# A change to a kernel

A Trainium2 kernel in Tile. Each change is traced through the code before it is run; then its result is given, and at the end why.

## The inputs

From the reference program:

~~~python
D_MODEL = 1024
BATCH = 1
SEQ = 2048
DEPTH = 1
HEAD_DIM = 64
A_HEADS = D_MODEL // 128
B_HEADS = D_MODEL // 256
C_HEADS = D_MODEL // 256
A_DIM = A_HEADS * HEAD_DIM
B_DIM = B_HEADS * HEAD_DIM
C_DIM = C_HEADS * HEAD_DIM
D_MIX = A_DIM + B_DIM + C_DIM
IN_SPLITS = (A_DIM, A_DIM, A_DIM, A_HEADS, 2 * B_DIM, B_DIM, B_HEADS, B_HEADS, B_DIM, C_DIM, C_DIM, C_DIM, C_DIM)
IN_WIDTH = 3 * A_DIM + A_HEADS + 4 * B_DIM + 2 * B_HEADS + 4 * C_DIM
Q_BLOCK = 128
MLSTM_CHUNK = 64
HGRN_CHUNK = 16
MLSTM_CONV = 4
FFN_CONV = 3
D_FF = ((8 * D_MODEL // 3 + 255) // 256) * 256
EPS = 1e-6
kernel_name = "hymba_fox_mlstm_hgrn2_trunk"
_drawn_inputs = setup_inputs
def setup_inputs(seed: int = 0) -> dict:
    key = jax.random.key(seed)
    ks = jax.random.split(key, 16)
    f32 = jnp.float32
    nrm = lambda k, shape, s: jax.random.normal(k, shape, f32) * s
    gate_offsets = jnp.concatenate([
        jnp.zeros((3 * A_DIM,), f32), jnp.linspace(1.0, 4.0, A_HEADS, dtype=f32),
        jnp.zeros((3 * B_DIM + B_HEADS,), f32), jnp.linspace(3.0, 6.0, B_HEADS, dtype=f32),
        jnp.zeros((B_DIM + 4 * C_DIM,), f32)])
    return {
        "x": nrm(ks[0], (BATCH, SEQ, D_MODEL), 1.0),
        "lb_logits": nrm(ks[1], (DEPTH, C_DIM), 0.5),
        "norm_mix_g": 1.0 + nrm(ks[2], (DEPTH, D_MODEL), 0.02),
        "w_in": nrm(ks[3], (DEPTH, D_MODEL, IN_WIDTH), D_MODEL ** -0.5),
        "b_in": nrm(ks[4], (DEPTH, IN_WIDTH), 0.02) + gate_offsets,
        "a_q_g": 1.0 + nrm(ks[5], (DEPTH, HEAD_DIM), 0.02),
        "a_k_g": 1.0 + nrm(ks[6], (DEPTH, HEAD_DIM), 0.02),
        "b_conv_w": nrm(ks[7], (DEPTH, MLSTM_CONV, 2 * B_DIM), MLSTM_CONV ** -0.5),
        "out_g": 1.0 + nrm(ks[8], (DEPTH, D_MIX), 0.02),
        "w_out": nrm(ks[9], (DEPTH, D_MIX, D_MODEL), D_MIX ** -0.5),
        "norm_ffn_g": 1.0 + nrm(ks[10], (DEPTH, D_MODEL), 0.02),
        "w_up": nrm(ks[11], (DEPTH, D_MODEL, 2 * D_FF), D_MODEL ** -0.5),
        "ffn_conv_w": nrm(ks[12], (DEPTH, FFN_CONV, 2 * D_FF), FFN_CONV ** -0.5),
        "ffn_conv_b": nrm(ks[13], (DEPTH, 2 * D_FF), 0.02),
        "w_down": nrm(ks[14], (DEPTH, D_FF, D_MODEL), D_FF ** -0.5),
    }
def setup_inputs(seed=0):
    import zlib
    import numpy as np
    out = dict(_drawn_inputs(seed))
    spreads = {}
    factors = {'a_q_g': 5.271, 'a_k_g': 5.204, 'out_g': 4.353, 'norm_ffn_g': 4.767, 'ffn_conv_b': 4.729}
    for name, (base, spread) in spreads.items():
        noise = np.random.default_rng([zlib.crc32(name.encode()), seed]).standard_normal(out[name].shape)
        drawn = base * np.exp(spread * noise) if base else spread * noise
        out[name] = __import__('jax').numpy.asarray(drawn.astype(out[name].dtype))
    for name, factor in factors.items():
        out[name] = (out[name] * factor).astype(out[name].dtype)
    return out
~~~

## The kernel

This version passes the check below. Parts that the changes do not touch are left out, as marked.

~~~python
from contextlib import ExitStack
import numpy as np
import concourse.bass as bass
import concourse.tile as tile
from concourse import mybir
from concourse._compat import with_exitstack
F32 = mybir.dt.float32
F32R = mybir.dt.float32r
BF16 = mybir.dt.bfloat16
U8 = mybir.dt.uint8
I32 = mybir.dt.int32
AF = mybir.ActivationFunctionType
ALU = mybir.AluOpType
AX = mybir.AxisListType
PSUM = bass.MemoryType.PSUM
DRAM = bass.MemoryType.DRAM
P = 128
T = 2048
D = 1024
DT = D // P
HD = 64
AH = 8
BH = 4
CH = 4
DFF = 2816
NP = DFF // P
BLK = 512
NBLK = T // BLK
# ... lines 29 to 37 stand in the diff
    "bo ci cg bv b0 b1 c0 c1 k0 k1 q0 q1 v0 v1",
    "bo ci cg bv b0 b1 c0 c1 v1 v0 k0 q0 k1 q1",
)
OFF_AQ, OFF_AK, OFF_AV, OFF_AF = 0, 512, 1024, 1536
OFF_BQK, OFF_BV, OFF_BI, OFF_BF, OFF_BO = 1544, 2056, 2312, 2316, 2320
OFF_CQ, OFF_CF, OFF_CI, OFF_CG = 2576, 2832, 3088, 3344
def shape_consts():
    i = np.arange(P)
    ident = np.eye(P, dtype=np.float32)
    mnat = np.where(i[None, :] > i[:, None], np.float32(NEG), np.float32(0)).astype(np.float32)
    mtr = np.where(i[None, :] < i[:, None], np.float32(NEG), np.float32(0)).astype(np.float32)
# ... lines 49 to 51 left out
    while h < P:
        m = (s // (2 * h) == t // (2 * h)) & ((s // h) % 2 == 0)
        masks.append(m[:, (i // h) % 2 == 1])
# ... lines 55 to 58 left out
    for h in range(BH):
        sel8[h::BH, h] = 1.0
        sel2[h, h // 2, (h % 2) * HD : (h % 2 + 1) * HD] = 1.0
    return {
        "ident": ident,
        "mnat": mnat,
        "mtr": mtr,
# ... lines 66 to 68 left out
    }
class K:
    def __init__(self, ctx, tc, a, out):
        self.ctx, self.tc, self.nc, self.a, self.out = ctx, tc, tc.nc, a, out
        self.n = 0
        self.ready = {}
    def nm(self, s):
        self.n += 1
        return f"{s}_{self.n}"
    def t(self, pool, shape, dt=F32, tag=None, bufs=None):
# ... lines 79 to 84 stand in the diff
    h = k.t(pool, shp, tag=tag + "h")
    u = k.t(pool, shp, tag=tag + "u")
    nc.vector.tensor_scalar(out=ms, in0=ss, scalar1=1.0 / n, scalar2=EPS * epsf, op0=ALU.mult, op1=ALU.add)
    nc.vector.tensor_scalar(out=h, in0=ss, scalar1=-0.5 / n, scalar2=-0.5 * EPS * epsf, op0=ALU.mult, op1=ALU.add)
    nc.vector.tensor_scalar(
# ... lines 90 to 101 stand in the diff
    xn = k.t(pool, [P, D], tag="xn")
    nc.scalar.activation(xn, x, AF.Square, accum_out=ss)
    rstd = k.t(pool, [P, 1], tag="nrs")
    rms_scale(k, pool, rstd, ss, D, 1.0, "n")
    nc.vector.scalar_tensor_tensor(xn, x, rstd, gb, op0=ALU.mult, op1=ALU.mult)
    to_T(k, psum, ptag, xn, hi, lo, tok)
def norms_to_T(k, pool, psum, ptag, xs, gb, hi, lo, tok):
    nc = k.nc
    n = len(xs)
    ss = k.t(pool, [P, 4], tag="nss")[:, 0:n]
    for i, x in enumerate(xs):
        t = tok + i * P
        nc.scalar.activation(
            lo[:, :, t : t + P], x.rearrange("p (a t) -> p a t", t=P), AF.Square, accum_out=ss[:, i : i + 1]
        )
    rstd = k.t(pool, [P, 4], tag="nrs")[:, 0:n]
    rms_scale(k, pool, rstd, ss, D, 1.0, f"n{n}")
    for i, x in enumerate(xs):
        nc.vector.scalar_tensor_tensor(x, x, rstd[:, i : i + 1], gb, op0=ALU.mult, op1=ALU.mult)
        to_T(k, psum, ptag, x, hi, lo, tok + i * P)
def to_T(k, psum, ptag, xn, hi, lo, tok):
    nc = k.nc
    for q in range(2):
        ps = k.t(psum, [P, 4, P], tag=ptag, bufs=2)
        for j in range(4):
            dt = 4 * q + j
            nc.tensor.transpose(ps[:, j, :], xn[:, dt * P : (dt + 1) * P], k.ident)
        h = hi[:, 4 * q : 4 * q + 4, tok : tok + P]
        nc.scalar.activation(h, ps, AF.Copy)
        nc.vector.tensor_tensor(lo[:, 4 * q : 4 * q + 4, tok : tok + P], ps, h.bitcast(F32), op=ALU.subtract)
def load_split(k, wp, src, tag="w", n=2):
    nc = k.nc
    width = src.shape[1]
    hi = k.t(wp, [P, DT, width], F32R, tag=tag + "hi")
    lo = k.t(wp, [P, DT, width], F32R, tag=tag + "lo")
    for q in range(0, DT, n):
        raw = k.t(wp, [P, n, width], tag=tag + "raw")
        nc.sync.dma_start(raw, src[q * P : (q + n) * P, :].rearrange("(dt p) c -> p dt c", p=P))
        h = hi[:, q : q + n, :]
        nc.scalar.activation(h, raw, AF.Copy)
        nc.gpsimd.tensor_tensor(lo[:, q : q + n, :], raw, h.bitcast(F32), op=ALU.subtract)
    return hi, lo
def mm3(nc, out, lhs, rhs, n, lsl, rsl):
    for i in range(n):
        for j, (a, b) in enumerate(((0, 0), (0, 1), (1, 0))):
            nc.tensor.matmul(out, lsl(lhs[a], i), rsl(rhs[b], i), start=(i == 0 and j == 0), stop=(i == n - 1 and j == 2))
def z_norm(k, hf, b, pz, psum, xbufs):
    hi = k.t(pz, [P, DT, BLK], F32R, tag="hhi")
    lo = k.t(pz, [P, DT, BLK], F32R, tag="hlo")
    n = 1 if hf == b == 0 else sum(bufs for _, _, bufs in xbufs)
    for t in range(0, 4, n):
        xs = []
        for tt in range(t, t + n):
            t0 = hf * HALF + b * BLK + tt * P
            xp, tag, bufs = xbufs[tt % len(xbufs)]
            x = k.t(xp, [P, D], tag=tag, bufs=bufs)
            k.nc.sync.dma_start(x, k.a["x"][0, t0 : t0 + P, :])
            if t0 == 0:
                k.nc.sync.dma_start(k.gmix, k.a["norm_mix_g"][0:1, :].broadcast_to([P, D]))
            xs.append(x)
        norms_to_T(k, pz, psum, "t", xs, k.gmix, hi, lo, t * P)
    return hi, lo
def z_groups(k, hf, pz, wp, psum, xbufs):
    nc = k.nc
    hts = [z_norm(k, hf, 0, pz, psum, xbufs[0])]
    yield
    w_in, b_in = k.a["w_in"][0], k.a["b_in"][0]
    def nat_mm(ps, w, b, tt):
        mm3(nc, ps, hts[b], w, DT, lambda x, i: x[:, i, tt * P : (tt + 1) * P], lambda x, i: x[:, i, :])
    def ct_group(off, dst, r0, c):
        w = load_split(k, wp, w_in[:, off : off + 256], n=4)
        for b in range(2):
            for ct in range(2):
                ps = k.t(psum, [P, BLK], tag="w")
                mm3(nc, ps, w, hts[b], DT, lambda x, i: x[:, i, ct * P : (ct + 1) * P], lambda x, i: x[:, i, :])
                st = k.t(pz, [P, BLK], tag="z", bufs=3)
                nc.scalar.activation(st, ps, AF.Identity, bias=k.col[:, c + ct : c + ct + 1])
                t0 = hf * HALF + b * BLK
                nc.scalar.dma_start(dst[r0 + ct * P : r0 + (ct + 1) * P, t0 : t0 + BLK], st)
                yield ct == 1
    def nat_group(off, kind, g):
# ... lines 183 to 187 left out
        for b in range(2):
# ... lines 189 to 191 left out
            for tp in range(2):
                t0 = hf * HALF + b * BLK + tp * 2 * P
# ... lines 194 to 220 left out
                elif kind[0] == "v":
                    z4 = z.rearrange("p tt (h d) -> p tt h d", d=HD)
                    for tt in range(2):
# ... lines 224 to 226 left out
                        nc.scalar.activation(v[:, :, 0:64], z4[:, tt], AF.Copy)
                        nc.gpsimd.tensor_tensor(
                            v[:, :, 65:129], z4[:, tt], v[:, :, 0:64].bitcast(F32), op=ALU.subtract
                        )
                        nc.sync.dma_start(
                            k.s_v[t0 + tt * P : t0 + (tt + 1) * P, 4 * g : 4 * g + 4, :], v.bitcast(F32)
                        )
                else:
                    if tp == 0:
                        zs, ss = [], k.t(pz, [P, 16], tag="ss")
                    zs.append((z, qk_squares(k, pz, z, ss[:, 8 * tp : 8 * tp + 8]), t0))
                    if tp == 1:
                        qk_norm_T(k, pz, psum, zs, ss, kind, g)
                if gated and tp == 1:
                    pr = k.t(psum, [36, BLK], tag="w")
                    for tt in range(4):
                        nc.tensor.transpose(pr[:, tt * P : (tt + 1) * P], pg[:, tt, :], k.ident)
                    (gates_a if kind == "va" else gates_b)(k, pz, pr, hf * 2 + b)
                yield tp == 1
    groups = {
# ... lines 247 to 252 left out
        "c0": ct_group(OFF_CQ, k.s_c, 0, 4),
# ... lines 254 to 256 left out
        "q0": nat_group(OFF_AQ, "q", 0),
# ... lines 258 to 261 left out
    order = ORDER[hf].split()
    order = order[:2] * 2 + [g for g in order[2:-2] for _ in range(2)] + order[-2:] * 2
    for n, i in enumerate(order):
        if n == 2:
            hts.append(z_norm(k, hf, 1, pz, psum, xbufs[1]))
        for end in groups[i]:
            if end:
                k.ready[i] = k.ready.get(i, 0) + 1
            yield
            if end:
                break
def qk_squares(k, pz, z, ss):
    nc = k.nc
    hi = k.t(pz, [P, 2, 2 * P], F32R, tag="h", bufs=3)
    sq = hi.bitcast(F32).rearrange("p c (a d) -> p (c a) d", d=HD)
    nc.scalar.activation(sq, z.rearrange("p tt (h d) -> p (tt h) d", d=HD), AF.Square)
    nc.vector.tensor_reduce(ss, sq, axis=AX.X, op=ALU.add)
    return hi
def qk_norm_T(k, pz, psum, zs, ss, kind, g):
    nc = k.nc
    rstd = k.t(pz, [P, 16], tag="rstd")
    rms_scale(k, pz, rstd, ss, HD, 1.0, "h")
    gcol = k.gq if kind == "q" else k.gk
    dhi, dlo = (k.s_qh, k.s_ql) if kind == "q" else (k.s_kh, k.s_kl)
    for n, (z, hi, t0) in enumerate(zs):
        z8 = z.rearrange("p tt (h d) -> p (tt h) d", d=HD)
        r8 = rstd[:, 8 * n : 8 * n + 8].unsqueeze(2).broadcast_to([P, 8, HD])
        nc.gpsimd.tensor_tensor(z8, z8, r8, op=ALU.mult)
        ps = k.t(psum, [P, 2, 2 * P], tag="t", bufs=2)
        for c in range(2):
            for tt in range(2):
                nc.tensor.transpose(
                    ps[:, c, tt * P : (tt + 1) * P],
                    z[:, tt, c * P : (c + 1) * P],
                    k.ident,
                )
        lo = k.t(pz, [P, 2, 2 * P], F32R, tag="l", bufs=2)
# ... lines 299 to 305 stand in the diff
    nc = k.nc
    n = z.shape[0]
    nc.vector.scalar_tensor_tensor(lf, z, -1.0, z, op0=ALU.mult, op1=ALU.max)
    nc.scalar.activation(lf, lf, AF.Tanh, scale=0.5)
    nc.scalar.activation(lf, lf, AF.Ln, scale=0.5, bias=k.half[0:n])
    nc.vector.scalar_tensor_tensor(lf, z, 0.0, lf, op0=ALU.min, op1=ALU.add)
def gates_a(k, pz, pr, blk):
    nc = k.nc
    A = slice(0, AH)
# ... lines 315 to 317 left out
    nc.scalar.activation(z[A], pr[A], AF.Copy)
# ... lines 319 to 322 left out
    nc.vector.scalar_tensor_tensor(fl[A], cs[A], -1.0, fc[A].bitcast(F32), op0=ALU.mult, op1=ALU.subtract)
    bs = slice(blk * BLK, (blk + 1) * BLK)
    nc.sync.dma_start(k.s_fc[:, 0, bs], fc[A].bitcast(F32))
    nc.sync.dma_start(k.s_fc[:, 1, bs], fl[A].bitcast(F32))
def gates_b(k, pz, pr, blk):
    nc = k.nc
    G, F = slice(0, 4), slice(32, 36)
# ... lines 330 to 334 left out
    nc.scalar.activation(z[0:36], pr[0:36], AF.Copy)
# ... lines 336 to 339 left out
    nc.vector.tensor_tensor(aa[G], z[G], bb[G], op=ALU.subtract)
# ... lines 341 to 353 left out
    rows = g(4)
    ah, al, mh, ml = rows.bitcast(F32R)[G], z.bitcast(F32R)[F], lf.bitcast(F32R)[F], bb.bitcast(F32R)[F]
    nc.vector.tensor_copy(ah, aa[G])
    nc.vector.tensor_tensor(al, aa[G], rows[G], op=ALU.subtract)
    w = lf
    nc.vector.tensor_tensor(ch4(w)[G], mp[G].unsqueeze(2).broadcast_to([4, 4, P]), mm4[G], op=ALU.subtract)
    nc.scalar.activation(rows[32:36], w[G], AF.Exp)
    nc.vector.tensor_tensor(aa4[G], aa4[G], mm4[G, :, P - 1 : P].broadcast_to([4, 4, P]), op=ALU.subtract)
    nc.scalar.activation(rows[64:68], aa[G], AF.Exp)
    nc.vector.tensor_tensor(bb[G], bb[G], mm[G], op=ALU.add)
    nc.scalar.activation(rows[96:100], bb[G], AF.Exp, scale=-1.0)
    nc.vector.tensor_copy(mm[F], mm[G])
    nc.vector.tensor_copy(mh, mm[F])
    nc.vector.tensor_tensor(ml, mm[F], lf[F], op=ALU.subtract)
    for i, x in enumerate((rows[G], z[F], lf[F], bb[F], rows[32:36], rows[64:68], rows[96:100])):
        nc.sync.dma_start(k.s_rows[blk, 4 * i : 4 * i + 4], x)
def phase_b(k, blk, pb, psum):
    nc = k.nc
    t0 = blk * BLK
    qk = k.t(pb, [P, 4, BLK], tag="b_qk")
    for ct in range(4):
# ... lines 375 to 385 left out
        nc.scalar.activation(th, y, AF.Tanh, scale=0.5)
# ... lines 387 to 396 left out
    rows = k.t(pb, [72, BLK], F32R, tag="rows")
# ... lines 398 to 401 left out
    pt = k.t(psum, [P, 4, 12], tag="b")
# ... lines 403 to 433 left out
        nc.tensor.matmul(pe, k.identb, k.mtr.unsqueeze(1).broadcast_to([P, 4, P]), start=False, stop=True)
# ... lines 435 to 439 left out
        ps = [k.t(psum, [P, 2, P], tag="b") for _ in range(2)]
# ... lines 441 to 493 left out
    sq = qk[:, 2:4, :].rearrange("p a (n d) -> p (a n) d", d=HD)
    nc.sync.dma_start(gate, k.s_n[t0 : t0 + BLK, 256:512].rearrange("(tt p) c -> p tt c", p=P))
    nc.scalar.activation(gate, gate, AF.Tanh, scale=0.5)
# ... lines 497 to 499 left out
    num = nd16[:, :, 0:64]
    finish_heads(k, pb, num, r, gate, 1.0, t0, 512, sq, sq)
def finish_heads(k, pb, num, r, gate, epsf, t0, col, sq, out):
    nc = k.nc
    nc.scalar.activation(sq, num, AF.Square)
    ss = k.t(pb, [P, 16], tag="f_ss")
    nc.vector.tensor_reduce(ss, sq, axis=AX.X, op=ALU.add)
    if r is not None:
        nc.vector.tensor_tensor(ss, ss, r, op=ALU.mult)
        nc.vector.tensor_tensor(ss, ss, r, op=ALU.mult)
# ... lines 510 to 513 left out
    nc.vector.tensor_tensor(out, num, s.unsqueeze(2).broadcast_to([P, 16, HD]), op=ALU.mult)
# ... lines 515 to 519 left out
def phase_c(k, blk, pb, psum):
    nc = k.nc
    t0 = blk * BLK
# ... lines 523 to 525 left out
    for j in range(2):
# ... lines 527 to 530 left out
        nc.scalar.activation(th, th, AF.Tanh, scale=0.5)
# ... lines 532 to 540 left out
        nc.scalar.activation(qt, zq, AF.Tanh, scale=0.5)
        q = k.q2
        att = k.t(pb, [P, 4, 2, P], tag="att")
# ... lines 544 to 565 left out
        yield
        for (r, i), eng in zip(heads, engs):
            eng.tensor_tensor(q[r, :, i, :], q[r, :, i, :], chunks(tot[r]), op=ALU.mult)
        h, lv = 1, 0
        while h < P:
# ... lines 571 to 573 left out
            rk = slice(0, P - h if h >= 32 else P)
            ps = k.t(psum, [P, 8, HD], tag="b")
# ... lines 576 to 583 left out
            nc.vector.copy_predicated(
                second(att[rk].rearrange("p c i t -> p (c i) t")),
                k.cmask[rk, lv, :].rearrange("p (n h) -> p n h", h=h).unsqueeze(1).broadcast_to([rk.stop, 8, nb, h]),
                ps[rk].rearrange("p m (n h) -> p m n h", h=h),
            )
            yield
            t4 = tot.rearrange("p (c n two) -> p c n two", c=4, two=2)
            k4 = kk.rearrange("p (c n two h) -> p c n two h", c=4, two=2, h=h)[:, :, :, 0, :]
            for (r, i), eng in zip(heads, engs):
                q4 = second(q[r, :, i, :])
                eng.tensor_tensor(q4, q4, t4[r, :, :, 0:1].broadcast_to([HD, 4, nb, h]), op=ALU.mult)
            engs[2].tensor_tensor(k4, k4, t4[:, :, :, 1:2].broadcast_to([P, 4, nb, h]), op=ALU.mult)
# ... lines 596 to 601 left out
        for c in range(4):
            yield
            cs = slice(c * P, (c + 1) * P)
            po = k.t(psum, [P, 2, HD], tag="b")
            for i in range(2):
                vh = v[:, c, (2 * j + i) * HD : (2 * j + i + 1) * HD]
                nc.tensor.matmul(po[:, i, :], att[:, c, i, :], vh, start=True, stop=False)
                nc.tensor.matmul(po[:, i, :], q[:, c, i, :], k.cstate[:, j, :], start=False, stop=True)
            nc.scalar.activation(oc[:, c, j], po, AF.Copy)
            pk = k.t(psum, [P, P], tag="b")
            nc.tensor.transpose(pk, kk[:, cs], k.ident)
            kn = k.t(pb, [P, P], tag="c_kn")
            nc.scalar.activation(kn, pk, AF.Copy)
            pu = k.t(psum, [P, P], tag="b")
            nc.tensor.matmul(pu, kn, v[:, c, j * P : (j + 1) * P], start=True, stop=True)
            for i in range(2):
                r = slice(i * HD, (i + 1) * HD)
                nc.vector.scalar_tensor_tensor(
# ... lines 620 to 622 left out
                    pu[r, i * HD : (i + 1) * HD],
                    op0=ALU.mult,
                    op1=ALU.add,
                )
    gate = k.t(pb, [P, 4, 256], tag="p4", bufs=2)
    for c in range(0, 4, 2):
        gz = k.t(pb, [P, 2, 256], tag="ld", bufs=2)
        gc = gate[:, c : c + 2, :]
        nc.sync.dma_start(gz, k.s_n[t0 + c * P : t0 + (c + 2) * P, 768:1024].rearrange("(tt p) c -> p tt c", p=P))
        nc.scalar.activation(gc, gz, AF.Tanh, scale=0.5)
        nc.vector.scalar_tensor_tensor(gc, gc, 1.0, gz, op0=ALU.add, op1=ALU.mult)
    nc.gpsimd.tensor_tensor(gate, gate, k.gbc[:, 256:512].unsqueeze(1).broadcast_to([P, 4, 256]), op=ALU.mult)
# ... lines 635 to 648 stand in the diff
    ld(KB[64:68], k.s_one[6:10])
    ld(KB[68:70], k.s_fc[h])
    ld(QA[0:64], k.s_qh[r])
    ld(QA[64:128], k.s_ql[r])
# ... lines 653 to 689 stand in the diff
    d = max(j - 4 * qb, 0)
# ... lines 691 to 787 stand in the diff
    order = [8 * hf + 4 * s + c for hf in range(2) for c in range(4) for s in range(2)]
    x2s = {}
    def load(i):
        y = k.t(py, [P, D], tag="yin", bufs=1)
        nc.sync.dma_start(y, k.s_y[i * P : (i + 1) * P, :])
        yh = k.t(py, [P, DT, P], F32R, tag="yh")
        yl = k.t(py, [P, DT, P], F32R, tag="yl")
        for q in range(2):
            ps = k.t(pst[q], [P, 4, P], tag="ty", bufs=1)
            for j in range(4):
                ct = 4 * q + j
                nc.tensor.transpose(ps[:, j, :], y[:, ct * P : (ct + 1) * P], k.ident)
            qs = slice(4 * q, 4 * q + 4)
            nc.scalar.activation(yh[:, qs, :], ps, AF.Copy)
            nc.vector.tensor_tensor(yl[:, qs, :], ps, yh[:, qs, :].bitcast(F32), op=ALU.subtract)
        return yh, yl
    def norm(i):
        hf, s, c = i // 8, i // 4 % 2, slice(i % 4 * P, (i % 4 + 1) * P)
        x = x2s.pop(i)
        ss = k.t(po, [P, 1], tag="nss")
        xn = k.t(po, [P, D], tag="xn", bufs=1)
        nc.scalar.activation(xn, x, AF.Square, accum_out=ss)
        rstd = k.t(po, [P, 1], tag="nrs")
        rms_scale(k, po, rstd, ss, D, 1.0, "n")
        nc.vector.scalar_tensor_tensor(xn, x, rstd, k.gffn, op0=ALU.mult, op1=ALU.mult)
        for q in range(2):
            ps = k.t(psn, [P, 4, P], tag="tn", bufs=2)
            for j in range(4):
                dt = 4 * q + j
                nc.tensor.transpose(ps[:, j, :], xn[:, dt * P : (dt + 1) * P], k.ident)
            pc = k.t(po, [P, 4, P], tag="pc", bufs=2)
            nc.scalar.activation(pc, ps, AF.Copy)
            nc.sync.dma_start(k.s_h[hf, q, s, :, :, c], pc)
        nc.sync.dma_start(k.s_x2[i * P : (i + 1) * P, :], x)
    y = load(order[0])
    for n, i in enumerate(order):
        x2 = x2s[i] = k.t(po, [P, D], tag="x2", bufs=2)
        nc.sync.dma_start(x2, a["x"][0, i * P : (i + 1) * P, :])
        ynext = load(order[n + 1]) if n + 1 < len(order) else None
        for m in range(2):
            ps = k.t(psw[n % 2], [P, BLK], tag="w", bufs=2)
            ns = slice(m * BLK, (m + 1) * BLK)
# ... lines 830 to 837 left out
def h_tiles(k, fx, names):
    for n in names.split():
        k.hp[n] = tuple(fx.tile([P, 4, BLK], F32R, tag=n + x, name=n + x) for x in "hl")
def h_split(k, n, dt, x, eng):
    h, lo = k.hp[n]
    k.nc.scalar.activation(h[:, dt, :], x, AF.Copy)
    eng.tensor_tensor(lo[:, dt, :], x, h[:, dt, :].bitcast(F32), op=ALU.subtract)
def h_unit(k, hf, part, dt):
# ... lines 846 to 848 left out
    def raw(q, s):
# ... lines 850 to 852 left out
    def sub(x, y):
        t = tmp()
        nc.vector.tensor_tensor(t, x, y, op=ALU.subtract)
        return t
    r12, r22 = raw(0, 1), raw(1, 1)
# ... lines 858 to 875 left out
def up_first(k):
    nc = k.nc
    raws = {}
    for n, q, ct in (("a11", 0, 0), ("a12", 1, 0), ("a22", 1, NP)):
        t = raws[n] = k.t(k.hpool, [P, 4, P], tag="w")
        src = k.a["w_up"][0][q * BLK : (q + 1) * BLK, ct * P : (ct + 1) * P]
# ... lines 882 to 890 left out
def up_blocks(k, fw, p, names):
    nc = k.nc
    def raw(q, ct):
        t = k.t(fw, [P, 4, P], tag="w")
        src = k.a["w_up"][0][q * BLK : (q + 1) * BLK, ct * P : (ct + 1) * P]
# ... lines 896 to 919 left out
    def product(ps, w, n, start=True):
# ... lines 921 to 935 left out
        nc.scalar.activation(u, ps, AF.Identity, scale=cw(2), bias=cw(3))
# ... lines 937 to 945 left out
    held = None
# ... lines 947 to 1012 left out
def ffn_down(k, hf, fw):
    nc = k.nc
    first = {}
# ... lines 1016 to 1019 left out
    def load_g(n, j):
        h, lo = (k.t(fw, [P, BLK], F32R, tag="w") for _ in range(2))
        raw = lo.bitcast(F32)
        nc.sync.dma_start(raw, k.s_g[hf, n, j])
        return raw, h, lo
    def load_w(n, j):
        h, lo = (k.t(fw, [P, BLK], F32R, tag="w") for _ in range(2))
        if n < 4:
            raw = lo.bitcast(F32)
            nc.sync.dma_start(raw, k.s_w[n, j])
        else:
            raw = k.t(fw, [P, BLK], tag="w")
# ... lines 1032 to 1037 left out
    steps = [(n, j) for n in range(7) for j in range(nj)]
    raws, ready = {}, {}
    def loads(i):
        n, j = steps[i]
        raws[i] = load_g(prods[n][0], j), load_w(prods[n][1], j)
# ... lines 1043 to 1068 left out
    def tt(o, x, y, op=ALU.add):
        nc.vector.tensor_tensor(o, x, y, op=op)
    st = {}
# ... lines 1072 to 1088 left out
    def store(n, i):
        if n in where:
            nc.sync.dma_start(quarter(out_at, *where[n])[:, i, :], st["x1" if n == 1 else "x"][i])
    side = {}
# ... lines 1093 to 1095 left out
        side[65] = lambda: up_first(k)
    later = {}
    tail = 3 if hf == 1 else 1
    with k.tc.manual_schedule():
# ... lines 1100 to 1103 left out
        tiles = {}
        for i, (n, j) in enumerate(steps):
# ... lines 1106 to 1115 left out
            if i in later:
                first = later.pop(i)() or first
# ... lines 1118 to 1139 left out
def tile_trunk(tc, a, out):
    with ExitStack() as ctx:
        _trunk(ctx, tc, a, out)
def merge(main, side, rate):
    due = 0.0
    for _ in main:
        due += rate()
        while due >= 1.0:
            due -= 1.0
            if next(side, False) is False:
                due = 0.0
                break
def _trunk(ctx, tc, a, out):
    nc = tc.nc
    k = K(ctx, tc, a, out)
    def pool(stack, name, bufs, **kw):
        if kw.get("space") is not DRAM:
            kw["reuse_waits"] = "tile"
        return stack.enter_context(tc.tile_pool(name=name, bufs=bufs, **kw))
    dp = pool(ctx, "scratch", 1, space=DRAM)
    for name, shape in (
# ... lines 1161 to 1164 left out
        ("s_v", [T, AH, 130]),
        ("s_fc", [AH, 2, T]),
# ... lines 1167 to 1175 left out
        ("s_y", [T, 1024]),
# ... lines 1177 to 1179 left out
    k.ident = cp.tile([P, P], F32, tag="ident", name="ident")
    nc.scalar.dma_start(k.ident, a["ident"])
# ... lines 1182 to 1184 left out
    pool(ctx, "pad", 1, side="right").tile([P, 8], F32, tag="padr", name="padr")
    with ExitStack() as ms:
        cm = pool(ms, "cmix", 1)
        def mconst(name, shape, dt=F32, src=None):
            t = cm.tile(list(shape), dt, tag=name, name=name)
            if src is not None:
                nc.sync.dma_start(t, src)
            return t
        bc = ExitStack()
        pb = pool(bc, "bc", 1, side="right")
        psb = pool(bc, "psb", 3, space=PSUM, side="right")
        k.q2 = pb.tile([P, 4, 2, P], F32, tag="q2", name="q2")
        nc.gpsimd.memset(k.q2, 0.0)
        with ExitStack() as zs:
            pz = pool(zs, "z", 2)
            wp = pool(zs, "w", 2)
            psw = pool(zs, "psw", 3, space=PSUM)
            k.gmix = pz.tile([P, D], F32, tag="gmix", name="gmix", bufs=1)
            xb, xw = ((pb, "v", 2), (pb, "p4", 2)), ((wp, "wraw", 2),)
            z = z_groups(k, 0, pz, wp, psw, (xb, xb))
            next(z)
            pz.tile([P, 24], F32, tag="padz", name="padz", bufs=1)
            state(k, mconst)
            for _ in range(ZC):
                next(z)
            consts(k, a, cp, mconst, pz, psw, cm)
# ... lines 1211 to 1233 stand in the diff
    fx = pool(ctx, "ffnx", 1)
    fx.tile([P, 64], F32, tag="padf", name="padf")
    k.hp = {}
    h_tiles(k, fx, "b11 b21 t1 t2 t4")
    k.hpool = pool(ctx, "hpool", 10)
    with ExitStack() as os_:
        po = pool(os_, "po", 2)
        k.gffn = po.tile([P, D], F32, tag="gffn", name="gffn", bufs=1)
        nc.sync.dma_start(k.gffn, a["norm_ffn_g"][0:1, :].broadcast_to([P, D]))
        pst = pool(os_, "pst", 2, space=PSUM)
        pso = pool(os_, "pso", 2, space=PSUM)
        psz = pool(os_, "psz", 1, space=PSUM)
        phase_out(k, w, py, (psy, psz), po, (psy, pso), pst)
    wo.close()
    fw = pool(ctx, "fw", 23, side="right")
    fx2 = pool(ctx, "ffnx2", 1, side="right")
    h_tiles(k, fx2, "t3 b22")
    psp = [pool(ctx, f"psp{i}", 1, space=PSUM) for i in range(4)]
    k.psp = [psp[i] for i in (2, 3, 1, 0)]
    first = up_first(k)()
    h_parts(k, 0, 1)
    for hf in range(2):
        ffn_up(k, hf, fw, first)
        first = ffn_down(k, hf, fw)
def mixers(k, pb, psum):
    for b in range(NBLK):
        while min(k.ready.get(g, 0) for g in ("bv", "bo", "b0", "b1", "ci", "cg", "c0", "c1")) <= b:
            yield False
        mb, mc = phase_b(k, b, pb, psum), phase_c(k, b, pb, psum)
        for _ in range(6):
            next(mb)
            yield True
        live = [mb, mc]
        while live:
            g = live.pop(0)
            if next(g, g) is not g:
                live.append(g)
            yield True
def state(k, mconst):
# ... lines 1273 to 1279 left out
    k.carry = mconst("carry", [AH, 3])
    nc.vector.memset(k.carry, 0.0)
    nc.vector.memset(k.carry[:, 2:3], NEG)
    k.bstate = mconst("bstate", [P, 2, 2, 65])
    nc.vector.memset(k.bstate, 0.0)
    k.cstate = mconst("cstate", [P, 2, HD])
    nc.vector.memset(k.cstate, 0.0)
def consts(k, a, cp, mconst, pz, psum, cm):
    nc = k.nc
    def cast(dst, src):
        raw = cm.tile([P, P], F32, tag="craw", name=k.nm("craw"))[:, 0 : src.shape[1]]
        nc.sync.dma_start(raw, src)
        nc.vector.tensor_copy(dst, raw)
    k.identb = mconst("identb", [P, P], BF16)
    k.mnat = mconst("mnat", [P, P], BF16)
    k.mtr = mconst("mtr", [P, P], BF16)
    k.allneg = mconst("allneg", [P, P], BF16)
    k.cmask = mconst("cmask", [P, 7, HD], U8)
    nc.vector.tensor_copy(k.identb, k.ident)
    cast(k.mnat, a["mnat"])
    cast(k.mtr, a["mtr"])
    nc.vector.memset(k.allneg, NEG)
    for i in range(7):
        cast(k.cmask[:, i, :], a["cmask"][:, i * HD : (i + 1) * HD])
# ... lines 1304 to 1330 left out
    ps = k.t(psum, [P, 28], tag="t", bufs=2)
# ... lines 1332 to 1336 left out
    for i, src in enumerate((a["ffn_conv_w"][0, 0], a["ffn_conv_w"][0, 1], a["ffn_conv_w"][0, 2], a["ffn_conv_b"][0])):
        fr = k.t(pz, [2 * NP, P], tag="pg")
        nc.sync.dma_start(fr, src.rearrange("(c p) -> c p", p=P))
        ps = k.t(psum, [P, 2 * NP], tag="t", bufs=2)
# ... lines 1341 to 1354 left out
_INS = [
# ... lines 1356 to 1358 left out
def kernel(**inputs):
# ... lines 1360 to 1362 left out
    src = {n: np.ascontiguousarray(inputs[n]) for n in _INS}
# ... lines 1364 to 1373 left out
~~~

## The check

Each version is built for the chip and then run in the instruction-level simulator with its race detector on. The run must end, and the outputs must be finite and agree with the reference within bounds. A version can fail by a data race, a semaphore race, a deadlock, NaN or inf, wrong values, a read of memory that it has not written, or a refusal by the build. The simulator fills memory that was never written with NaN and refuses most reads of bytes that still belong to an earlier tile. Tile gives a tile its slot at its first write; tiles of one tag take their slots in the order in which the code first writes them, while other ready work may be reordered; a deadlock over slots is found when the kernel is built.

## Change 1, to the kernel above

~~~diff
--- before.py
+++ after.py
@@ -29,9 +29,10 @@
 HALF = 1024
 EPS = 1e-6
 NEG = -1e30
-SKEW, LEAD0, LEAD = 2, 8, 22
-PLM = 3
-RZ0, RZ1, RA = 2.2, (2.2, 4.7), 2
+SKEW, LEAD0, LEAD = 3, 8, 22
+PLM = 4
+RZ0, RZ1 = 2.4, (2.4, 7.0)
+WO, WOS = 48, 24
 ZC = 6
 AHEAD = 4
 ORDER = (
@@ -79,6 +80,9 @@
         kw = {} if bufs is None else {"bufs": bufs}
         return pool.tile(list(shape), dt, tag=tag, name=self.nm(tag), **kw)
 def rms_scale(k, pool, out, ss, n, epsf, tag):
+    for _ in rms_steps(k, pool, out, ss, n, epsf, tag):
+        pass
+def rms_steps(k, pool, out, ss, n, epsf, tag):
     nc = k.nc
     shp = list(ss.shape)
     ms = k.t(pool, shp, tag=tag + "m")
@@ -90,12 +94,14 @@
         out=out.bitcast(I32), in0=ms.bitcast(I32), scalar1=-0.5, scalar2=float(0x5F3759DF), op0=ALU.mult, op1=ALU.add
     )
     for _ in range(3):
+        yield
         if shp[1] == 1:
             nc.vector.scalar_tensor_tensor(u, out, h, out, op0=ALU.mult, op1=ALU.mult)
         else:
             nc.vector.tensor_tensor(u, out, out, op=ALU.mult)
             nc.vector.tensor_tensor(u, u, h, op=ALU.mult)
         nc.vector.scalar_tensor_tensor(out, u, 1.5, out, op0=ALU.add, op1=ALU.mult)
+    yield
 def norm_to_T(k, pool, psum, ptag, x, gb, hi, lo, tok):
     nc = k.nc
     ss = k.t(pool, [P, 1], tag="nss")
@@ -299,7 +305,7 @@
         nc.scalar.activation(hi, ps, AF.Copy, scale=gcol)
         nc.vector.scalar_tensor_tensor(lo, ps, gcol, hi.bitcast(F32), op0=ALU.mult, op1=ALU.subtract)
         for dst, src in ((dhi, hi), (dlo, lo)):
-            nc.sync.dma_start(
+            nc.scalar.dma_start(
                 dst[g * 256 : (g + 1) * 256, t0 : t0 + 2 * P].rearrange("(c p) t -> p c t", p=P), src.bitcast(F32)
             )
 def log_sigmoid(k, lf, z):
@@ -635,14 +641,25 @@
     num = oc.rearrange("p c j i d -> p (c j i) d")
     sq = att.rearrange("p c i (n d) -> p (c i n) d", d=HD)
     finish_heads(k, pb, num, None, gate, 4.0, t0, 768, sq, num)
-def att_prep(k, h, pa, psum, st):
-    nc = k.nc
+class Later:
+    def __init__(self):
+        self.t, self.todo = 0, {}
+    def put(self, steps, f):
+        self.todo.setdefault(self.t + steps, []).append(f)
+    def step(self):
+        for f in self.todo.pop(self.t, ()):
+            f()
+        self.t += 1
+    def drain(self):
+        while self.todo:
+            self.step()
+def att_load(k, h, st):
     r = slice(h * HD, (h + 1) * HD)
     QA, KA, QB, KB = (k.t(k.pat[f"{t[1]}{h % 2}"], [P, T], F32R, tag=t) for t in ("QA", "KA", "QB", "KB"))
     V = k.t(k.pat[f"V{h % 2}"], [P, 16, 130], F32R, tag="V")
-    st.update(QA=QA, KA=KA, QB=QB, KB=KB, V=V, h=h, o=None)
+    st.update(QA=QA, KA=KA, QB=QB, KB=KB, V=V, h=h)
     def ld(dst, src):
-        nc.sync.dma_start(dst.bitcast(F32), src)
+        k.nc.sync.dma_start(dst.bitcast(F32), src)
     ld(QB[0:64], k.s_qh[r])
     ld(KB[0:64], k.s_kh[r])
     ld(QB[64:70], k.s_one[0:6])
@@ -653,37 +670,45 @@
     ld(KA[0:64], k.s_kl[r])
     ld(KA[64:128], k.s_kh[r])
     ld(V, k.s_v[:, h, :].rearrange("(jt p) c -> p jt c", p=P))
-    for qb in range(4):
-        mx = k.t(pa, [P, 4, 4], tag="mx")
-        if qb < 3:
-            nc.vector.memset(mx, NEG)
-        for i in range(4):
-            q0 = qb * BLK + i * P
-            for kb in range(qb + 1):
-                last = kb == qb
-                n = P * (i + 1) if last else BLK
-                nn = max(n, 256)
-                ps = k.t(psum, [P, BLK], tag="m", bufs=2)
-                nc.tensor.matmul(
-                    ps[:, 0:nn], QB[0:70, q0 : q0 + P], KB[0:70, kb * BLK : kb * BLK + nn], start=True, stop=not last
+def att_maxima(k, sts, pa, ps, later):
+    nc = k.nc
+    for st in sts:
+        for qb in range(4):
+            QB, KB = st["QB"], st["KB"]
+            mx = k.t(pa, [P, 4, 4], tag="mx")
+            if qb < 3:
+                nc.vector.memset(mx, NEG)
+            for i in range(4):
+                q0 = qb * BLK + i * P
+                for kb in range(qb + 1):
+                    last = kb == qb
+                    n = P * (i + 1) if last else BLK
+                    nn = max(n, 256)
+                    m = k.t(ps["m"], [P, BLK], tag="m")
+                    nc.tensor.matmul(
+                        m[:, 0:nn], QB[0:70, q0 : q0 + P], KB[0:70, kb * BLK : kb * BLK + nn], start=True, stop=not last
+                    )
+                    if last:
+                        nc.tensor.matmul(m[:, n - P : n], k.identb, k.mnat, start=False, stop=True)
+                    nc.vector.tensor_reduce(mx[:, i, kb : kb + 1], m[:, 0:n], axis=AX.X, op=ALU.max)
+                    if i < 3 or not last:
+                        yield
+            def rows(mx=mx, QB=QB, qb=qb):
+                m4 = k.t(pa, [P, 4], tag="m4")
+                nc.vector.tensor_reduce(m4, mx, axis=AX.X, op=ALU.max)
+                later.put(1, lambda: put(m4))
+            def put(m4, QB=QB, qb=qb):
+                pm = k.t(ps["x"], [4, P], tag="x")
+                nc.tensor.transpose(pm, m4, k.ident)
+                nc.vector.tensor_tensor(
+                    QB[64:68, qb * BLK : (qb + 1) * BLK].rearrange("p (i q) -> p i q", q=P),
+                    pm.unsqueeze(1).broadcast_to([4, 4, P]),
+                    k.ident[0:4, 0:4].unsqueeze(2).broadcast_to([4, 4, P]),
+                    op=ALU.mult,
                 )
-                if last:
-                    nc.tensor.matmul(ps[:, n - P : n], k.identb, k.mnat, start=False, stop=True)
-                nc.vector.tensor_reduce(mx[:, i, kb : kb + 1], ps[:, 0:n], axis=AX.X, op=ALU.max)
-                if i < 3 or not last:
-                    yield
-        m4 = k.t(pa, [P, 4], tag="m4")
-        nc.vector.tensor_reduce(m4, mx, axis=AX.X, op=ALU.max)
-        pm = k.t(psum, [4, P], tag="m", bufs=2)
-        nc.tensor.transpose(pm, m4, k.ident)
-        nc.vector.tensor_tensor(
-            QB[64:68, qb * BLK : (qb + 1) * BLK].rearrange("p (i q) -> p i q", q=P),
-            pm.unsqueeze(1).broadcast_to([4, 4, P]),
-            k.ident[0:4, 0:4].unsqueeze(2).broadcast_to([4, 4, P]),
-            op=ALU.mult,
-        )
-        yield
-def att_scores(k, st, pa, psum, qb, j):
+            rows()
+            yield
+def att_scores(k, st, pa, ps, qb, j):
     nc = k.nc
     QA, KA, QB, KB = (st[x] for x in ("QA", "KA", "QB", "KB"))
     js = slice(j * P, (j + 1) * P)
@@ -691,97 +716,159 @@
     c0 = min(d * P, 256)
     q0 = d * P
     qs = slice(qb * BLK + c0, (qb + 1) * BLK)
-    ps = k.t(psum, [P, BLK], tag="s", bufs=2)
-    nc.tensor.matmul(ps[:, c0:], KB[0:70, js], QB[0:70, qs], start=True, stop=False)
-    nc.tensor.matmul(ps[:, c0:], KA[:, js], QA[:, qs], start=False, stop=j < 4 * qb)
+    s = k.t(ps["s"], [P, BLK], tag="s")
+    nc.tensor.matmul(s[:, c0:], KB[0:70, js], QB[0:70, qs], start=True, stop=False)
+    nc.tensor.matmul(s[:, c0:], KA[:, js], QA[:, qs], start=False, stop=j < 4 * qb)
     if j >= 4 * qb:
-        nc.tensor.matmul(ps[:, q0 : q0 + P], k.identb, k.mtr, start=False, stop=d < 3)
+        nc.tensor.matmul(s[:, q0 : q0 + P], k.identb, k.mtr, start=False, stop=d < 3)
         if d == 3:
-            nc.tensor.matmul(ps[:, c0:q0], k.identb, k.allneg, start=False, stop=True)
-    pf = k.t(pa, [P, BLK], tag="pf", bufs=3)
-    nc.scalar.activation(pf[:, c0:], ps[:, c0:], AF.Exp)
-    ph = k.t(pa, [P, BLK], F32R, tag="ph", bufs=3)
+            nc.tensor.matmul(s[:, c0:q0], k.identb, k.allneg, start=False, stop=True)
+    pf = k.t(pa, [P, BLK], tag="pf", bufs=4)
+    nc.scalar.activation(pf[:, c0:], s[:, c0:], AF.Exp)
+    ph = k.t(pa, [P, BLK], F32R, tag="ph", bufs=4)
     nc.scalar.activation(ph[:, c0:], pf[:, c0:], AF.Copy)
-    pl = k.t(pa, [P, BLK], F32R, tag="pl", bufs=3)
-    eng = nc.vector if j % PLM == PLM - 1 else nc.gpsimd
-    eng.tensor_tensor(pl[:, c0:], pf[:, c0:], ph[:, c0:].bitcast(F32), op=ALU.subtract)
-    return c0, ph, pl
-def att_values(k, st, pa, psum, qb, j, c0, ph, pl):
-    nc = k.nc
-    V = st["V"]
+    pl = k.t(pa, [P, BLK], F32R, tag="pl", bufs=4)
+    def low(eng):
+        eng.tensor_tensor(pl[:, c0:], pf[:, c0:], ph[:, c0:].bitcast(F32), op=ALU.subtract)
+    return low, (c0, ph, pl)
+def att_values(k, st, pa, ps, later, qb, j, c0, ph, pl):
+    nc = k.nc
+    V, h = st["V"], st["h"]
     if j == 0:
-        st["po"] = k.t(psum, [65, BLK], tag="pv", bufs=1)
-        if st["o"] is None:
-            st["o"] = k.t(k.pat[f"o{st['h'] % 2}"], [P, 16, 65], tag="ao")
-    po, o = st["po"], st["o"]
+        st["po"] = k.t(ps["pv"], [65, BLK], tag="pv")
+    po = st["po"]
     nj = 4 * qb + 4
     nc.tensor.matmul(po[:, c0:], V[:, j, 0:65], ph[:, c0:], start=j == 0, stop=False)
     nc.tensor.matmul(po[0:64, c0:], V[:, j, 65:129], ph[:, c0:], start=False, stop=False)
     nc.tensor.matmul(po[:, c0:], V[:, j, 0:65], pl[:, c0:], start=False, stop=j == nj - 1)
     if j < nj - 1:
         return
-    oT = k.t(k.pat["oT"], [65, BLK], tag="oT")
-    nc.scalar.activation(oT, po, AF.Copy)
-    pt = k.t(psum, [P, 4, 65], tag="m", bufs=2)
-    for tt in range(4):
-        nc.tensor.transpose(pt[:, tt, :], oT[:, tt * P : (tt + 1) * P], k.ident[0:65, 0:65])
-    nc.vector.tensor_copy(o[:, 4 * qb : 4 * qb + 4, :], pt)
-    if st["h"] == AH - 1:
-        att_finish(k, st["h"], pa, o, 4 * qb, 4)
+    def out():
+        oT = k.t(k.pat["oT"], [65, BLK], tag="oT")
+        nc.scalar.activation(oT, po, AF.Copy)
+        later.put(1, lambda: turn(oT))
+    def turn(oT):
+        pt = k.t(ps["x"], [P, 4, 65], tag="x")
+        for tt in range(4):
+            nc.tensor.transpose(pt[:, tt, :], oT[:, tt * P : (tt + 1) * P], k.ident[0:65, 0:65])
+        if qb == 0:
+            st["o"] = k.t(k.pat[f"o{h % 2}"], [P, 16, 65], tag="ao")
+        nc.vector.tensor_copy(st["o"][:, 4 * qb : 4 * qb + 4, :], pt)
+    later.put(1, out)
+    if h == AH - 1:
+        att_finish(k, st, pa, 4 * qb, 4, later, 4)
     elif qb == 3:
-        att_finish(k, st["h"], pa, o, 0, 16)
-def att_finish(k, h, pa, o, t0, n):
-    nc = k.nc
-    o = o[:, t0 : t0 + n, :]
-    r = slice(h * HD, (h + 1) * HD)
-    num = o[:, :, 0:64]
-    rl = k.t(pa, [P, n], tag="rl")
-    nc.vector.reciprocal(rl, o[:, :, 64])
-    sq = k.t(pa, [P, n, HD], tag="asq", bufs=1)
-    nc.scalar.activation(sq, num, AF.Square)
-    ss = k.t(pa, [P, n], tag="ass")
-    nc.vector.tensor_reduce(ss, sq, axis=AX.X, op=ALU.add)
-    nc.vector.tensor_tensor(ss, ss, rl, op=ALU.mult)
-    nc.vector.tensor_tensor(ss, ss, rl, op=ALU.mult)
-    s = k.t(pa, [P, n], tag="as")
-    rms_scale(k, pa, s, ss, HD, 1.0, "a")
-    nc.vector.tensor_tensor(s, s, rl, op=ALU.mult)
-    nc.vector.tensor_tensor(sq, num, s.unsqueeze(2).broadcast_to([P, n, HD]), op=ALU.mult)
-    nc.gpsimd.tensor_tensor(sq, sq, k.ga[:, r].unsqueeze(1).broadcast_to([P, n, HD]), op=ALU.mult)
-    nc.gpsimd.dma_start(k.s_y[t0 * P : (t0 + n) * P, r].rearrange("(tt p) d -> p tt d", p=P), sq)
-def attention(k, pa, psum):
+        att_finish(k, st, pa, 0, 16, later, 4)
+def att_finish(k, st, pa, t0, n, later, wait):
+    nc = k.nc
+    r = slice(st["h"] * HD, (st["h"] + 1) * HD)
+    w = {}
+    pieces = [slice(i, i + 4) for i in range(0, n, 4)]
+    def first():
+        o = st["o"][:, t0 : t0 + n, :]
+        w["num"] = o[:, :, 0:64]
+        w["rl"] = k.t(pa, [P, n], tag=f"rl{n}")
+        w["sq"] = k.t(pa, [P, n, HD], tag=f"asq{n}", bufs=1 if n == 16 else 2)
+        w["ss"] = k.t(pa, [P, n], tag=f"ass{n}")
+        nc.vector.reciprocal(w["rl"], o[:, :, 64])
+    def square(c):
+        nc.scalar.activation(w["sq"][:, c], w["num"][:, c], AF.Square)
+    def total(c):
+        nc.vector.tensor_reduce(w["ss"][:, c], w["sq"][:, c], axis=AX.X, op=ALU.add)
+    def scale():
+        nc.vector.tensor_tensor(w["ss"], w["ss"], w["rl"], op=ALU.mult)
+        nc.vector.tensor_tensor(w["ss"], w["ss"], w["rl"], op=ALU.mult)
+        w["s"] = k.t(pa, [P, n], tag=f"as{n}")
+        w["chain"] = rms_steps(k, pa, w["s"], w["ss"], HD, 1.0, f"a{n}")
+    def link():
+        next(w["chain"], None)
+    def times(c):
+        if c.start == 0:
+            nc.vector.tensor_tensor(w["s"], w["s"], w["rl"], op=ALU.mult)
+        nc.vector.tensor_tensor(
+            w["sq"][:, c], w["num"][:, c], w["s"][:, c].unsqueeze(2).broadcast_to([P, 4, HD]), op=ALU.mult
+        )
+    def gain(c):
+        nc.gpsimd.tensor_tensor(
+            w["sq"][:, c], w["sq"][:, c], k.ga[:, r].unsqueeze(1).broadcast_to([P, 4, HD]), op=ALU.mult
+        )
+    def store():
+        nc.sync.dma_start(k.s_y[t0 * P : (t0 + n) * P, r].rearrange("(tt p) d -> p tt d", p=P), w["sq"])
+    i = wait
+    later.put(i, first)
+    for c in pieces:
+        later.put(i, lambda c=c: square(c))
+        later.put(i + 1, lambda c=c: total(c))
+        i += 1
+    i += 1
+    later.put(i, scale)
+    for _ in range(4):
+        later.put(i, link)
+        i += 1
+    for c in pieces:
+        later.put(i, lambda c=c: times(c))
+        later.put(i + 1, lambda c=c: gain(c))
+        i += 1
+    later.put(i + 2, store)
+def attention(k, pa, ps, side):
     sts = [{} for _ in range(AH)]
-    def preps():
-        for h in range(AH):
-            yield from att_prep(k, h, pa, psum, sts[h])
-    prep = preps()
-    for _ in range(LEAD0):
-        next(prep)
-        yield
-    lead, pend = LEAD0, []
-    for h, st in enumerate(sts):
-        for qb in range(4):
-            for j in range(4 * qb + 4):
-                pend.append((st, pa, psum, qb, j, *att_scores(k, st, pa, psum, qb, j)))
-                if len(pend) > SKEW:
-                    att_values(k, *pend.pop(0))
-                for _ in range(2 if lead < LEAD else 1):
-                    next(prep, None)
-                    lead += 1
-                lead -= 1
-                yield
-    for x in pend:
-        att_values(k, *x)
-    yield
-def w_out_load(k, pw, pr):
+    later = Later()
+    with k.tc.manual_schedule():
+        att_load(k, 0, sts[0])
+        att_load(k, 1, sts[1])
+        mx = att_maxima(k, sts, pa, ps, later)
+        for _ in range(LEAD0):
+            next(mx)
+            later.step()
+        lead, pend, low, t = LEAD0, [], None, 0
+        for h, st in enumerate(sts):
+            for qb in range(4):
+                for j in range(4 * qb + 4):
+                    prev, (low, x) = low, att_scores(k, st, pa, ps, qb, j)
+                    pend.append((st, pa, ps, later, qb, j, *x))
+                    for f in side.get(t, ()):
+                        f()
+                    if prev is not None:
+                        prev(k.nc.vector)
+                    if t % PLM < PLM - 1:
+                        low(k.nc.gpsimd)
+                        low = None
+                    for _ in range(2 if lead < LEAD else 1):
+                        next(mx, None)
+                        lead += 1
+                    lead -= 1
+                    if len(pend) > SKEW:
+                        att_values(k, *pend.pop(0))
+                        if h and qb == 0 and j == SKEW - 1 and h + 1 < AH:
+                            att_load(k, h + 1, sts[h + 1])
+                    later.step()
+                    t += 1
+        if low is not None:
+            low(k.nc.vector)
+        for x in pend:
+            att_values(k, *x)
+            later.step()
+        later.drain()
+def w_out_load(k, pw, pr, side, t, every):
     nc = k.nc
     whi = [k.t(pw, [P, D], F32R, tag=f"wohi{ct}") for ct in range(DT)]
     wlo = [k.t(pw, [P, D], F32R, tag=f"wolo{ct}") for ct in range(DT)]
+    raws = {}
+    def load(ct):
+        raws[ct] = k.t(pr, [P, D], tag="woraw")
+        nc.sync.dma_start(raws[ct], k.a["w_out"][0, ct * P : (ct + 1) * P, :])
+    def split(ct, c):
+        nc.scalar.activation(whi[ct][:, c], raws[ct][:, c], AF.Copy)
+    def low(ct, c):
+        nc.gpsimd.tensor_tensor(wlo[ct][:, c], raws[ct][:, c], whi[ct][:, c].bitcast(F32), op=ALU.subtract)
     for ct in range(DT):
-        raw = k.t(pr, [P, D], tag="woraw")
-        nc.sync.dma_start(raw, k.a["w_out"][0, ct * P : (ct + 1) * P, :])
-        nc.scalar.activation(whi[ct], raw, AF.Copy)
-        nc.gpsimd.tensor_tensor(wlo[ct], raw, whi[ct].bitcast(F32), op=ALU.subtract)
+        side.setdefault(t, []).append(lambda ct=ct: load(ct))
+        for i in range(2):
+            c = slice(i * BLK, (i + 1) * BLK)
+            n = t + every // 2 + 4 * i
+            side.setdefault(n, []).append(lambda ct=ct, c=c: split(ct, c))
+            side.setdefault(n + 1, []).append(lambda ct=ct, c=c: low(ct, c))
+        t += every
     return whi, wlo
 def phase_out(k, w, py, pst, po, psw, psn):
     nc, a = k.nc, k.a
@@ -1211,23 +1298,23 @@
             mix = mixers(k, pb, psb)
             merge(z, mix, lambda: RZ0)
             merge(z_groups(k, 1, pz, wp, psw, (xw, xw)), mix, lambda: RZ1[k.ready["c1"] >= 3])
+            for _ in mix:
+                pass
+        bc.close()
+        wo = ExitStack()
+        wor = ExitStack()
         with ExitStack() as at:
             k.pat = {n: pool(at, "at_" + n, 1) for n in ("ga", "oT", "B0", "B1", "A0", "A1", "V1", "o1")}
             pa = pool(at, "att", 2)
             k.pat.update((n, pool(at, "at_" + n, 1)) for n in ("o0", "V0"))
-            psa = pool(at, "psa", 2, space=PSUM)
+            psa = {n: pool(at, "ps" + n, b, space=PSUM) for n, b in (("m", 3), ("s", 2), ("x", 1), ("pv", 2))}
             k.ga = k.pat["ga"].tile([P, 512], F32, tag="ga", name="ga", bufs=1)
             nc.sync.dma_start(k.ga, a["out_g"][0:1, 0:512].broadcast_to([P, 512]))
-            att = attention(k, pa, psa)
-            for _ in mix:
-                for _ in range(RA):
-                    next(att, None)
-            bc.close()
-            wo = ExitStack()
-            wor = ExitStack()
-            w = w_out_load(k, pool(wo, "wo", 1, side="right"), pool(wor, "wor", 1, side="right"))
-            for _ in att:
-                pass
+            side = {}
+            w = w_out_load(
+                k, pool(wo, "wo", 1, side="right"), pool(wor, "wor", 1, side="right"), side, WO, WOS
+            )
+            attention(k, pa, psa, side)
     wor.close()
     py = pool(wo, "y", 2, side="right")
     psy = pool(wo, "psy", 1, space=PSUM, side="right")
~~~

### Trace

1. The hunks, in the diff's order.
 - Constants: SKEW 3, PLM 4, new RZ0/RZ1, RA gone, WO=48, WOS=24.
 - `rms_scale` becomes a drain of the generator `rms_steps`.
 - q/k scratch stores move from the sync to the scalar queue.
 - `Later` queues closures by step; `att_load` is split from the preparation.
 - `att_maxima`: PSUM tags "m" and "x", SBUF "mx" and "m4", rows 64:68 of QB.
 - `att_scores`: PSUM "s"; pf/ph/pl with 4 slots; `low` is deferred.
 - `att_values`: PSUM "pv" and "x", tags oT and ao.
 - `att_finish`: tags with suffix 16 or 4; the store goes to sync.
 - `attention`: a straight loop under `manual_schedule`.
 - `w_out_load`: its work is filed in `side`.
 - `_trunk`: mix drained inside `zs`, `bc` closed earlier, four PSUM pools.

2. `rms_steps`. It yields three times at the top of the loop body and once at the end. `rms_scale` exhausts it, so other callers emit the same instructions. In `att_finish` four `link` calls run it: the first does the setup, the second body 1, the third body 2, the fourth body 3. `s` is therefore complete after the fourth link.

3. Scalar-queue stores. `hi` is written by ScalarE and `lo` by VectorE, both earlier in the code. The store waits for VectorE, whose own inputs are earlier ScalarE and TensorE work. No cycle forms, and the later loads of `s_qh` and the rest are ordered through tracked DRAM accesses.

4. Does each QB row 64:68 reach its block before the scores read it? Per head the maxima yield 4, 8, 12, 16 times, 40 in all, matching 40 score units.
 - Before t=0, eight `next` calls and eight steps run. `rows` for qb 0 happens in step 3, `put` in step 4.
 - Then two units run per step until `lead` is 22. Unit 12 (end of qb 1) falls in t=1, its `put` in t=2; scores of qb 1 start at t=4.
 - Unit 24 falls in t=7, needed at t=12. After t=13, 36 units are done; unit 40 falls in t=17, `put` in t=18, needed at t=24.
 - In steady state t+22 units precede step t. The largest block needs 16 beyond its start, leaving six steps, and `put` takes one.
 Every write precedes its reads.

5. `lambda: put(m4)` looks up `put` late. Could the generator have redefined it? `def put` comes only after all units of the next block, at the fourth `next` at the earliest. Between `rows` and the step running the lambda at most three calls happen, even at two per step. `put` has QB and qb bound as defaults, and `m4` is local to each `rows` call. The right block is written.

6. Loads. `att_load(k, 0, ...)` and `(k, 1, ...)` come first. For h≥1 the load of h+1 occurs at qb 0, j = SKEW-1 = 2, after `att_values` popped the unit three back, namely j=15 of head h-1's last block. That is the last reader of V in the slot to be reused; QA, KA, QB and KB had their last score read one unit before head h began. Maxima of head h+1 begin at local unit 18 of head h, so `st["QB"]` exists. With the load after those reads in code order, its slot wait points backwards only.

7. pf/ph/pl slots. At step t unit t is written, then unit t-3 is popped. Live are t-3 to t, four tiles for `bufs=4`; t-4 was consumed in step t-1. For t%4==3 the `pl` write is deferred: `prev, (low, x) = low, att_scores(...)` keeps the old closure, and `prev(k.nc.vector)` runs before the new `low(k.nc.gpsimd)`. First writes of tag pl stay in order, and the pop at t+3 finds it written. The last unit, t=319, has 319%4=3; `if low is not None` writes it before the remaining values.

8. PSUM: m 3, s 2, x 1, pv 2 make exactly 8 banks. `psw` closes with `zs` and `psb` with `bc.close()`, both before these pools open. Each tile is at most 2048 bytes (`pt` is 4*65*4 = 1040). "m", "s" and "x" tiles are written and read within one call. `po` is read by `out` one step after its last matmul, and the next block takes the other slot. GpSimd only touches pf, ph, pl, sq and w_out tiles, all in SBUF.

9. Output path. With the final value at step T, `out` runs at T+1 and `turn` at T+2; `first` runs at T+4, so `st["o"]` is filled for that block. The `oT` slot is free again after T+2, and blocks finish at least four steps apart.

10. `att_finish`, n=16: squares at 4 to 7, totals 5 to 8, `scale` and the first link at 9 in that list order, links to 12, `times` 13 to 16, `gain` 14 to 17, `store` at 19. Heads are 40 steps apart, so one `asq16` slot suffices. For n=4: first 4, total 5, scale 6, links 6 to 9, times 10, gain 11, store 13. Head 7's blocks 0 and 1 finish 8 units apart, so block 1 takes `asq4` at 12 while block 0 stores at 13; its two slots cover that. Lambdas bind `c=c`, and each call has its own `w`.

11. `Later.step` pops the current list before running it, and callbacks put at least one step ahead, so nothing is lost. `drain` continues until chained entries are gone, which includes head 7's last store.

12. `w_out_load`: load at t, splits at t+12 and t+16, lows at t+13 and t+17, next load at t+24. The single `woraw` slot is freed in code order. The last low falls at 216+17=233, inside 320 steps. All of whi and wlo are written before `phase_out`.

13. Mixers. `for _ in mix` runs after `z_groups` of both halves, so every `ready` count is 4 and `yield False` cannot spin. The new rates only alter interleaving; the `ready` gate still guards scratch reads. The second half takes x tiles from wp, and the first half's use of pb "v" and "p4" precedes any mixer start.

14. Space. Attention pools other than pa: 2048+2048+65536+16640+8320 = 94592 bytes. pa is about 24576+4096+2048+1100 = 31820. The w_out pools are 65536+4096 = 69632. The sum, about 196000, leaves about 16900 of 208 KiB for constants. The printed ones (bstate, cstate, masks and ident among them) are a few KiB; others are left out, so that total cannot be closed.

15. Weighing. No step found a backward slot wait, late write or illegal operand. The riskiest new access is the deferred `put` into QB[64:68] read by the scores; `later.put(1, lambda: put(m4))` with the lead of 22 closes it. The remaining doubt is space and unseen constants. The forecast is a pass.

Verdict before the run: it passes the check (chance of passing: 88 in 100).

### Result

The version passed the check.

## Why change 1 passed

A near version deadlocked:

~~~text
DeadlockException: Deadlock detected!
Tile asq_3174_15350 (needed by I-15353, InstActivation from kernel.py::774) is waiting for a slot of tag 'asq' of pool 'att' (bufs=1); all of that tag's slots are held by asq_3148_15265.
Tile s_3194_15408 (needed by I-15409, InstMatmult from kernel.py::721) is waiting for a slot of tag 's' of pool 'pss' (bufs=2); all of that tag's slots are held by s_3176_15354, s_3185_15380.
If the tiles on a line above must be live at the same time, raise bufs= for their tag or give some of them another tag.
  line 1456, in kernel: with tile.TileContext(nc, schedule_with_timeline_sim=True) as tc:
~~~

From that version to this one (the hunks that bear on the fault; 4 others are left out):

~~~diff
--- before.py
+++ after.py
@@ -753,24 +752,26 @@
         for tt in range(4):
             nc.tensor.transpose(pt[:, tt, :], oT[:, tt * P : (tt + 1) * P], k.ident[0:65, 0:65])
-        later.put(1, lambda: nc.vector.tensor_copy(o[:, 4 * qb : 4 * qb + 4, :], pt))
+        if qb == 0:
+            st["o"] = k.t(k.pat[f"o{h % 2}"], [P, 16, 65], tag="ao")
+        nc.vector.tensor_copy(st["o"][:, 4 * qb : 4 * qb + 4, :], pt)
     later.put(1, out)
     if h == AH - 1:
-        att_finish(k, h, pa, o, 4 * qb, 4, later, 4)
+        att_finish(k, st, pa, 4 * qb, 4, later, 4)
     elif qb == 3:
-        att_finish(k, h, pa, o, 0, 16, later, 4)
-def att_finish(k, h, pa, o, t0, n, later, wait):
-    nc = k.nc
-    o = o[:, t0 : t0 + n, :]
-    r = slice(h * HD, (h + 1) * HD)
-    num = o[:, :, 0:64]
+        att_finish(k, st, pa, 0, 16, later, 4)
+def att_finish(k, st, pa, t0, n, later, wait):
+    nc = k.nc
+    r = slice(st["h"] * HD, (st["h"] + 1) * HD)
     w = {}
     pieces = [slice(i, i + 4) for i in range(0, n, 4)]
     def first():
-        w["rl"] = k.t(pa, [P, n], tag="rl")
-        w["sq"] = k.t(pa, [P, n, HD], tag="asq", bufs=1)
-        w["ss"] = k.t(pa, [P, n], tag="ass")
+        o = st["o"][:, t0 : t0 + n, :]
+        w["num"] = o[:, :, 0:64]
+        w["rl"] = k.t(pa, [P, n], tag=f"rl{n}")
+        w["sq"] = k.t(pa, [P, n, HD], tag=f"asq{n}", bufs=1 if n == 16 else 2)
+        w["ss"] = k.t(pa, [P, n], tag=f"ass{n}")
         nc.vector.reciprocal(w["rl"], o[:, :, 64])
     def square(c):
-        nc.scalar.activation(w["sq"][:, c], num[:, c], AF.Square)
+        nc.scalar.activation(w["sq"][:, c], w["num"][:, c], AF.Square)
     def total(c):
         nc.vector.tensor_reduce(w["ss"][:, c], w["sq"][:, c], axis=AX.X, op=ALU.add)
~~~

The easiest place to break is the handover from head 6 to head 7 in `att_finish`. Let T be the step of head 6's last value. Its squares run at T+4 to T+7, but `times` runs at T+13 to T+16, `gain` at T+14 to T+17 and `store` at T+19. Head 7's first block ends at T+4, so its `square` first writes its own tile at T+8, while head 6's tile still has uses to come.

Here the two tiles have separate tags: `tag=f"asq{n}", bufs=1 if n == 16 else 2`. The two `asq4` slots also let block 1 write at T+16 before block 0's store at T+17.

The near version had `tag="asq", bufs=1`. The message has `asq_3174_15350` (first writer an `InstActivation`) waiting on `asq_3148_15265`. The gap of 26 names fits head 6 followed by head 7's first block. On VectorE, head 7's `total` at T+9 stands before head 6's `times` at T+13, so the slot is never freed. The blocked ScalarE queue also holds up the exponentials, likely why both `s` slots stay held.

Deciding rule: under `manual_schedule`, a slot must not be needed by an instruction that stands, or whose dependent work stands, ahead of those that free it on the same engine. The message gives the slots; the code gives the order.

On a chip. No chip run of this version is shown, and a pass in the simulator leaves that open.

The trace in hindsight. The forecast was right. Step 10 decided it: its offsets (4 to 19 for n=16, 4 to 13 for n=4) recount correctly, and it keeps `asq16` and `asq4` apart. It does not state that head 7's first block starts at T+8 inside head 6's T+4 to T+19, the overlap that the split tag closes; step 15 named the deferred `put` as the riskiest access instead.

Step 8 is false in "GpSimd only touches pf, ph, pl, sq and w_out tiles": `gain` also reads `k.ga`, which is in SBUF too.

Step 14 left the space total open because constants are left out; the pass settles that the build found room.

To carry over. When work is deferred by fixed step counts under `manual_schedule`, check for each single-slot tag whether the next tile's first write comes before the previous tile's last use, particularly where the block size changes, as from heads 0 to 6 to head 7.
